# A change to a kernel

A Trainium2 kernel in Tile. Each change is traced through the code before it is run; then its result is given, and at the end why.

## The inputs

From the reference program:

~~~python
D_MODEL = 1024
BATCH = 1
SEQ = 512
DEPTH = 1
DEC_BATCH = 1
DEC_SEQ = 32
PAST_LEN = 128
CHUNK = 64
PLE_DIM = 256
M_HEADS = 4
M_INNER = 2 * D_MODEL
M_HD = M_INNER // M_HEADS
CONV_W = 4
H_EXPAND = 128
H_WIDTH = D_MODEL
H_HEADS = H_WIDTH // H_EXPAND
IN_SIZES = (M_INNER, M_INNER, M_INNER, M_HEADS, M_HEADS, H_WIDTH, H_WIDTH, H_WIDTH, H_WIDTH, D_MODEL, D_MODEL)
N_IN = 3 * M_INNER + 2 * M_HEADS + 4 * H_WIDTH + 2 * D_MODEL
EPS = 1e-6
kernel_name = 'mlstm_hgrn2_gated_stream_step'
_drawn_inputs = setup_inputs
def setup_inputs(seed: int = 0) -> dict:
    key = jax.random.key(seed)
    ks = jax.random.split(key, 32)
    nrm = lambda k, s, sc: jax.random.normal(k, s, jnp.float32) * sc
    return {
        'x_prompt': nrm(ks[0], (BATCH, SEQ, D_MODEL), 1.0),
        'x_sample': nrm(ks[1], (DEC_BATCH, DEC_SEQ, D_MODEL), 1.0),
        'state_conv': nrm(ks[2], (DEPTH, DEC_BATCH, CONV_W - 1, M_INNER), 1.0),
        'state_mlstm_C': nrm(ks[3], (DEPTH, DEC_BATCH, M_HEADS, M_HD, M_HD), 0.05),
        'state_mlstm_n': nrm(ks[4], (DEPTH, DEC_BATCH, M_HEADS, M_HD), 0.05),
        'state_mlstm_m': nrm(ks[5], (DEPTH, DEC_BATCH, M_HEADS), 1.0),
        'state_hgrn': nrm(ks[6], (DEPTH, DEC_BATCH, H_HEADS, H_EXPAND, H_EXPAND), 0.1),
        'p_prompt': nrm(ks[7], (DEPTH, BATCH, SEQ, PLE_DIM), 1.0),
        'p_sample': nrm(ks[8], (DEPTH, DEC_BATCH, DEC_SEQ, PLE_DIM), 1.0),
        'norm_g': 1.0 + nrm(ks[9], (DEPTH, D_MODEL), 0.1),
        'w_in': nrm(ks[10], (DEPTH, D_MODEL, N_IN), D_MODEL ** -0.5),
        'b_ig': nrm(ks[11], (DEPTH, M_HEADS), 0.1),
        'b_fg': jnp.linspace(3.0, 6.0, M_HEADS)[None, :] + nrm(ks[12], (DEPTH, M_HEADS), 0.1),
        'conv_w': nrm(ks[13], (DEPTH, CONV_W, M_INNER), CONV_W ** -0.5),
        'conv_b': nrm(ks[14], (DEPTH, M_INNER), 0.02),
        'w_qm': nrm(ks[15], (DEPTH, M_HEADS, M_HD, M_HD), M_HD ** -0.5),
        'w_km': nrm(ks[16], (DEPTH, M_HEADS, M_HD, M_HD), M_HD ** -0.5),
        'mnorm_g': 1.0 + nrm(ks[17], (DEPTH, M_INNER), 0.1),
        'm_skip': 1.0 + nrm(ks[18], (DEPTH, M_INNER), 0.1),
        'w_brm': nrm(ks[19], (DEPTH, M_INNER, D_MODEL), M_INNER ** -0.5),
        'hgrn_lb': nrm(ks[20], (DEPTH + 1, H_WIDTH), 0.1),
        'hnorm_g': 1.0 + nrm(ks[21], (DEPTH, H_WIDTH), 0.1),
        'w_brh': nrm(ks[22], (DEPTH, H_WIDTH, D_MODEL), H_WIDTH ** -0.5),
        'w_out': nrm(ks[23], (DEPTH, D_MODEL, D_MODEL), D_MODEL ** -0.5),
        'w_ple': nrm(ks[24], (DEPTH, PLE_DIM, D_MODEL), PLE_DIM ** -0.5),
        'w_pg': nrm(ks[25], (DEPTH, D_MODEL, D_MODEL), D_MODEL ** -0.5),
        'final_g': 1.0 + nrm(ks[26], (D_MODEL,), 0.1),
    }
def setup_inputs(seed=0):
    import zlib
    import numpy as np
    out = dict(_drawn_inputs(seed))
    spreads = {}
    factors = {'state_hgrn': 8.0, 'm_skip': 3.442}
    for name, (base, spread) in spreads.items():
        noise = np.random.default_rng([zlib.crc32(name.encode()), seed]).standard_normal(out[name].shape)
        drawn = base * np.exp(spread * noise) if base else spread * noise
        out[name] = __import__('jax').numpy.asarray(drawn.astype(out[name].dtype))
    for name, factor in factors.items():
        out[name] = (out[name] * factor).astype(out[name].dtype)
    return out
~~~

## The kernel

This version passes the check below. Parts that the changes do not touch are left out, as marked.

~~~python
from contextlib import ExitStack, nullcontext
import numpy as np
import concourse.bass as bass
import concourse.tile as tile
from concourse import mybir
from concourse._compat import with_exitstack
F32 = mybir.dt.float32
F32R = mybir.dt.float32r
I32 = mybir.dt.int32
U8 = mybir.dt.uint8
AF = mybir.ActivationFunctionType
ALU = mybir.AluOpType
P = 128
D = 1024
KD = D // P
NS = 32
NP = 512
T = NS + NP
# ... lines 19 to 21 left out
KH = HD // P
HH = 8
NB = NP // P
VW = HD + 4
VH = VW // 2
EPS = 1e-6
NEG = -1e30
# ... lines 29 to 38 stand in the diff
NPIECE = 5
AHEAD = 3
SCRATCH = 1024
RAWAHEAD = 4
WQ = 256
BRCONV = 2
EARLY = 8
# ... lines 46 to 52 stand in the diff
V_FG, V_CW, V_CB, V_MG, V_SK, V_LB, V_HG, V_CS, V_GV = 0, 8, 72, 88, 104, 120, 136, 144, 192
NV = 195
@with_exitstack
def hybrid_step(ctx: ExitStack, tc: tile.TileContext, a, o):
    nc = tc.nc
    V, S, G, PE = nc.vector, nc.scalar, nc.gpsimd, nc.tensor
    cp = ctx.enter_context(tc.tile_pool(name="cp", bufs=1))
    wp = ctx.enter_context(tc.tile_pool(name="wp", bufs=NPIECE))
    xp = ctx.enter_context(tc.tile_pool(name="xp", bufs=KD // 2))
    sp = ctx.enter_context(tc.tile_pool(name="sp", bufs=NSLOT))
    tp = ctx.enter_context(tc.tile_pool(name="tp", bufs=2))
    pa = ctx.enter_context(tc.tile_pool(name="pa", bufs=2, space=bass.MemoryType.PSUM))
    dr = ctx.enter_context(tc.tile_pool(name="dr", bufs=1, space=bass.MemoryType.DRAM))
    pd = ctx.enter_context(tc.tile_pool(name="pd", bufs=4, space=bass.MemoryType.PSUM))
    def slot(name, dt=F32):
# ... lines 68 to 73 stand in the diff
        return ap.rearrange("p (a b) -> p a b", a=2)
    def phalves(name):
        return [pd.tile([P, 512], F32, tag="h", name=f"{name}{b}") for b in range(2)]
    def half(b):
        return slice(b * TH, (b + 1) * TH)
    def paux(name):
        return pa.tile([P, 2, 512], F32, tag="a", name=name)
    def split(src, name):
        hi, lo = slot(name + "h", F32R), slot(name + "l", F32R)
        S.copy(hi[:, :T], src)
        V.tensor_tensor(lo[:, :T], src, hi[:, :T].bitcast(F32), ALU.subtract)
        return hi, lo
    def pair_tile(name, ring):
        t = xp.tile([P, 2 * T], F32R, tag=f"x{ring}", name=name)
        return t[:, :T], t[:, T:]
    def psplit(src, name, ring):
        hi, lo = pair_tile(name, ring)
        S.copy(hi, src)
        V.tensor_tensor(lo, src, hi.bitcast(F32), ALU.subtract)
        return hi, lo
    def raw_piece(src, name):
        raw = wp.tile([P, WP], F32, tag="wr", name=name, bufs=NRAW)
        nc.sync.dma_start(raw[:, : src.shape[-1]], src)
        return raw
    made = {}
    def split_piece(raw, name, cols=WP, chunk=WP, eng=V):
        hi = wp.tile([P, WP], F32R, tag="wh", name=name + "h")
        lo = wp.tile([P, WP], F32R, tag="wl", name=name + "l")
        for c in range(0, cols, chunk):
            c = slice(c, min(c + chunk, cols))
# ... lines 104 to 112 left out
    def dense(w, off, step, m, xs, name):
        both = phalves(name)
        n = len(xs)
        for k, (xh, xl) in enumerate(xs):
            for j, (x, xx) in enumerate(((0, xh), (0, xl), (1, xh))):
                for b in range(2):
                    PE.matmul(
                        both[b][:m, :TH],
                        part(w, off + k * step, m, x),
# ... lines 122 to 125 left out
        return [t[:m, :TH] for t in both]
    def rsqrt(y, v, p, n, iters=3):
        t = small("rsq_t", [P, 8], I32)
        u = small("rsq_u", [P, 8])
        V.tensor_scalar(t[:p, :n], v.bitcast(I32), 1, None, ALU.logical_shift_right)
        V.tensor_scalar(y.bitcast(I32), t[:p, :n], -1, 0x5F3759DF, ALU.mult, ALU.add)
        for _ in range(iters):
# ... lines 133 to 135 left out
    vec = cp.tile([P, NV], F32, name="vec")
    def pick(out, op, base, chan, step, keep, fill):
        G.memset(out, keep)
        G.affine_select(
            out=out, in_=out, compare_op=op, fill=fill, base=base, pattern=[[step, P]], channel_multiplier=chan
# ... lines 141 to 148 stand in the diff
    for k in range(KD - 2):
        load(k)
        if k == 3:
            nc.sync.dma_start(vec, a["vec"])
    gv = vec[:MH, V_GV : V_GV + 3]
    ident = cp.tile([P, P], F32, name="ident")
    pick(ident, ALU.not_equal, 0, 1, -1, 0.0, 1.0)
    ones = cp.tile([P, 2], F32, name="ones")
    G.memset(ones, 1.0)
    zero4 = cp.tile([P, 4], F32, name="zero4")
    G.memset(zero4, 0.0)
    one4 = cp.tile([P, 4], F32, name="one4")
    G.memset(one4, 0.0)
    G.memset(one4[:, 0:1], 1.0)
    def vcol(i):
        return vec[:, i : i + 1]
    def rms_cols(acc, blocks, name, pc=None):
        pc = pc or paux(name + "pc")
        n = len(blocks)
        st = small("rms_s", [P, 8])
        V.memset(st[:, :n], 1.0)
        for i, (t0, m) in enumerate(blocks):
            PE.matmul(pc[:m, 0, 2 * i : 2 * i + 2], acc[:, t0 : t0 + m], ones, start=True, stop=True)
# ... lines 172 to 194 left out
    def conv_in(ft, acc, raw):
        ub = conv_tile(ft)
        for b, places in enumerate(conv_parts(ub)):
            for d, c in places:
                if raw:
                    V.tensor_tensor(d, acc[b][:, c], rb[:, b * TH + c.start : b * TH + c.stop], ALU.mult)
                else:
                    S.copy(d, acc[b][:, c])
        return ub
    def conv_scale(ub):
        for d, c in ((slice(3, 35), slice(0, NS)), (slice(38, 550), slice(NS, T))):
# ... lines 206 to 209 left out
    def steps(both, w, ks, off=0, step=P, m=P):
        for k in ks:
            for j, (x, xx) in enumerate(((0, x0[k][0]), (0, x0[k][1]), (1, x0[k][0]))):
                for b in range(2):
                    PE.matmul(
                        both[b][:m, :TH],
                        part(w, off + k * step, m, x),
# ... lines 217 to 220 left out
    uo = cp.tile([P, 16, 2, 3], F32, name="uo")
    ya_d = dr.tile([KD, P, T], F32, name="ya_d")
    ya = []
    st8 = [dict(ub=[], cc=[], cs=[], vt=[], z=[]) for _ in range(MH)]
    cmask = cp.tile([P, P], F32, name="cmask")
    pick(cmask, ALU.is_ge, 0, -1, 1, 0.0, NEG)
    anti = cp.tile([P, P], F32, name="anti")
    pick(anti, ALU.not_equal, 1 - P, 1, 1, 0.0, 1.0)
    cmask3 = cp.tile([3 * NS, NS], F32, name="cmask3")
    vone = cp.tile([3 * NS, 4], F32, name="vone")
    for i in range(3):
# ... lines 232 to 240 stand in the diff
    one, other = half(0), half(1)
    def xf_sums(k):
        ring = f"x{int(k in (1, 2))}"
        h = xp.tile([P, 4, TH], F32R, tag=ring, name=f"xfh{k}")
        l = xp.tile([P, 4, TH], F32R, tag=ring, name=f"xfl{k}")
        u = cp.tile([P, T], F32, tag="lm", name=f"xu{k}")
        x11, x12 = u[:, one], u[:, other]
        x21, x22 = (tp.tile([P, TH], F32, tag="half", name=f"xv{k}{b}", bufs=3) for b in range(2))
        (h1, l1), (h2, l2) = ([t.bitcast(F32) for t in xs[i]] for i in (k, k + KD // 2))
        V.tensor_tensor(u, h1, l1, ALU.add)
        for b, t in enumerate((x21, x22)):
# ... lines 252 to 256 left out
        S.copy(h[:, :2], two(u))
        V.tensor_tensor(l[:, :2], two(u), h[:, :2].bitcast(F32), ALU.subtract)
        S.copy(h[:, 2], x21)
        V.tensor_tensor(l[:, 2], x21, h[:, 2].bitcast(F32), ALU.subtract)
        S.mul(h[:, 3], x22, -1.0)
# ... lines 262 to 264 left out
    class One:
        def __init__(self, key, unit, cut, then):
            self.key, self.unit, self.cut, self.then = key, unit, cut, then
            self.ps = None
        def raws(self):
            return [(self.unit, 0), (self.unit, 1)]
        def blocks(self, times):
            return [
                (
                    times[i],
                    [(self.unit, i // 2)] if i % 2 == 0 else [],
                    self.prepare(i // 2) if i % 2 == 0 else None,
                    self.run(i),
                    [self.key] if i == 3 else [],
                )
                for i in range(4)
            ]
        def prepare(self, i):
            def make(raw):
                if i == 0:
                    self.w = []
                self.w.append(split_piece(raw[self.unit, i], f"wi{self.unit}{i}"))
            return make
        def run(self, i):
            def go():
                if i == 0:
                    self.ps = phalves(f"d{self.unit}")
                halves = (slice(0, self.cut), slice(self.cut, T))
                for k in (2 * i, 2 * i + 1):
                    xh, xl = xs[k]
                    for j, (x, xx) in enumerate(((0, xh), (0, xl), (1, xh))):
                        for b, c in enumerate(halves):
                            PE.matmul(
                                self.ps[b][:, : c.stop - c.start],
                                part(self.w, k * P, P, x),
                                xx[:, c],
                                start=(k == 0 and j == 0),
                                stop=(k == KD - 1 and j == 2),
                            )
                    if k == KD - 1:
                        self.then(self.ps)
                    yield
            return go
# ... lines 308 to 316 stand in the diff
        def blocks(self, times):
            a, b = self.unit, self.other
            k = self.keys
            return [
                (times[0], [(a, 0)], self.make("a11"), self.run("a11", 0, True, self.after1), []),
                (times[1], [(b, 0), (b, 1)], self.make("s2"), self.run("s2", 0, False, self.after6), []),
                (times[2], [(a, 1)], self.make("a12"), self.run("a12", 1, True, self.after2), []),
                (times[3], [], self.make("s3"), self.run("s3", 0, False, self.after7), []),
                (times[4], [], self.make("s1"), self.run("s1", 1, True, self.after5), []),
                (times[5], [], self.make("a22"), self.run("a22", 0, False, self.after4), [k[1]]),
                (times[6], [], self.make("s4"), self.run("s4", 1, False, self.after3), [k[0]]),
            ]
        def make(self, form):
            def go(raw):
                a, b = self.unit, self.other
                q = self.sums
                def add(name, x, y):
                    q[name] = wp.tile([P, WP], F32, tag="wu", name=f"w{name}{a}", bufs=NSUM)
# ... lines 335 to 378 left out
        def put(self, i, b, ps, t, how):
            with tc.high_priority():
                for d, c in self.tiles[i][1][b]:
                    if how == "add":
                        V.tensor_tensor(d, ps[:, c], t[:, c], ALU.add)
                    elif how == "minus":
                        V.scalar_tensor_tensor(d, ps[:, c], -1.0, t[:, c], ALU.mult, ALU.subtract)
                    else:
                        S.mul(d, ps[:, c], -1.0)
# ... lines 388 to 391 left out
        def after7(self, ps):
            self.keep("t167", ps)
            if self.late is not None:
                self.put(1, 1, self.late, self.t["t167"], "minus")
        def after2(self, ps):
            self.put(0, 0, ps, self.t["t1"], "add")
        def after5(self, ps):
            if "t167" in self.t:
                self.put(1, 1, ps, self.t["t167"], "minus")
            else:
                self.late = ps
        def after4(self, ps):
            self.put(1, 0, ps, None, "flip")
            self.thens[1](self.tiles[1][0])
        def after3(self, ps):
            self.put(0, 1, ps, self.t["t16"], "add")
            self.thens[0](self.tiles[0][0])
    def pair(what, f, unit, dest, then):
# ... lines 410 to 429 stand in the diff
            self.order = [b for *_, b in sorted(order, key=lambda x: x[:3])]
            for i, b in enumerate(self.order):
                for key in b[4]:
                    self.when[key] = 2 * (i + 1)
            self.loads = [r for b in self.order for r in b[1]]
            self.raw, self.loaded, self.made = {}, 0, 0
            self.rest = self.steps()
        def prepare(self, upto):
            while self.made < min(upto, len(self.order)):
# ... lines 439 to 444 left out
                if b[2]:
                    with tc.issue_after(self.behind.ins) if self.behind is not None else nullcontext():
                        b[2](self.raw)
                self.made += 1
        def steps(self):
            for i, b in enumerate(self.order):
                self.prepare(i + 1 + AHEAD)
                yield from b[3]()
        def to(self, n):
            while self.done < n:
                next(self.rest, None)
                self.done += 1
# ... lines 457 to 487 left out
    def fill(h):
        def value(f, t):
            st8[h]["vt"][f] = t
# ... lines 491 to 521 left out
        ct = tp.tile([P, T + NS], F32, tag="bc", name="rst")
        rst = ct[:MH, :T]
        ct = tp.tile([P, T + NS], F32, tag="bc", name="d0")
        d0 = ct[:MH, :T]
        S.activation(fg, fg, AF.Identity, bias=gv[:, 1:2])
# ... lines 527 to 529 left out
        S.activation(e, e, AF.Ln, bias=1.0)
# ... lines 531 to 554 left out
        S.activation(em, em, AF.Exp, scale=-1.0)
# ... lines 556 to 589 left out
    def stage_decay(h):
        bc = tp.tile([P, T + NS], F32, tag="bc", name=f"bc{h}")
        nc.sync.dma_start(bc, nm_d[h : h + 1, :].to_broadcast([P, T + NS]))
        d01 = [slot(f"dm{h}0"), slot(f"dm{h}1")]
        d2 = slot(f"dm{h}2")
# ... lines 595 to 599 left out
        for j in range(NB):
            for i in range(j, NB):
                d = dj[j][:, (i - j) * P : (i - j + 1) * P]
                src = d if i == j else bc[:, NS + i * P : NS + (i + 1) * P]
                S.activation(d, src, AF.Exp, bias=col[:, combo[(j, i)], h : h + 1])
        decayed = S.activation(ds, ds, AF.Exp, bias=cols[:, 0, h : h + 1])
        wi = cp.tile([P, NS], F32, name=f"wi{h}")
        G.tensor_copy(wi, bc[:, T : T + NS])
        st8[h].update(dj=dj, ds=ds, wi=wi, decayed=decayed)
    def triple(src, name, after=None):
        t = small(name, [P, KH, 3, NS], bufs=1)
        for f in range(KH):
            with tc.issue_after(after.ins) if after is not None else nullcontext():
                last = G.tensor_copy(t[:, f], src[f][:, :NS].rearrange("p (o t) -> p o t", o=1).to_broadcast([P, 3, NS]))
        return t.rearrange("p f o t -> p f (o t)"), last
    def stage_k(h):
        cs = st8[h]["cs"]
        kf, ks = [], []
        for u in range(2):
            w = st8[h].pop("wk", None) or weight(a["w_km"][h, u], f"wk{h}{u}", eng=V if h else G)
            for f in range(2):
                acc = dense(w, f * P, 256, P, cs, f"k{h}{u}{f}")
                t = eslot(f"kf{h}{u}{f}")
                for b in range(2):
                    read = S.mul(t[:, half(b)], acc[b], HD**-0.5)
                if u == 0:
                    first = read
                kf.append(t)
                kh, kl = slot(f"kh{h}{u}{f}", F32R), slot(f"kl{h}{u}{f}", F32R)
                S.copy(kh[:, :NP], t[:, NS:T])
                V.tensor_tensor(kl[:, :NP], t[:, NS:T], kh[:, :NP].bitcast(F32), ALU.subtract)
                ks.append((kh, kl))
        ksm, copied = triple(kf, "ksm")
        st8[h].update(kf=kf, ks=ks, ksm=ksm, copied=copied)
        return first
    def stage_q(h, u):
        t = st8[h]
        if u == 0:
            t.update(qs=[], qf=small("qf", [P, KH * NS]), qw=small("qw", [P, KH, 2, NS], F32R))
        w = t.pop("wq", None) or weight(a["w_qm"][h, u], f"wq{h}{u}")
# ... lines 640 to 646 stand in the diff
                    read = S.copy(qh[:, half(b)], acc[b])
                    low = V.tensor_tensor(ql[:, half(b)], acc[b], qh[:, half(b)].bitcast(F32), ALU.subtract)
            t["qs"].append((qh, ql))
        if u:
            with tc.issue_after(read.ins):
                S.activation(small("silu", [1, 2]), ident[:1, :2], AF.Silu)
        return low
    def stage_scores(h):
        dj, ds, wi, ks, ksm, qs, qf, qw = (st8[h][k] for k in ("dj", "ds", "wi", "ks", "ksm", "qs", "qf", "qw"))
        for i in range(KH):
            qt = small("qt", [P, NS])
            G.tensor_tensor(qt, qf[:, i * NS : (i + 1) * NS], wi, ALU.mult)
            G.tensor_copy(qw[:, i, 0], qt)
            G.tensor_tensor(qw[:, i, 1], qt, qw[:, i, 0].bitcast(F32), ALU.subtract)
        sh2, sl2 = slot(f"sh2{h}", F32R), slot(f"sl2{h}", F32R)
        st = []
        for j in range(NB):
            pn = paux(f"sc{h}{j}")
            n = NP - j * P
            for f in range(KH):
                for i, (x, y) in enumerate(((0, 0), (0, 1), (1, 0))):
                    PE.matmul(
                        pn[:, 0, :n],
# ... lines 670 to 684 left out
        pn = paux(f"scs{h}")
# ... lines 686 to 699 left out
    def memory(h, f, kw, vv, pool=paux):
        pn = pool(f"C{h}{f}")
        pn = pn if isinstance(pn, list) else [pn[:, 0], pn[:, 1]]
# ... lines 703 to 719 left out
        yield
    kv_d = dr.tile([2 * NB, 2, P, VW], F32, name="kv_d")
    def mchain(h, pump):
        t = st8[h]
        kf, ksm, wi = t["kf"], t["ksm"], t["wi"]
        kw = []
        for b in range(NB):
            yield 4 if h else 1
            pt = paux(f"kt{h}{b}")
            for f in range(KH):
                PE.transpose(pt[:, 0, f * P : (f + 1) * P], kf[f][:, NS + b * P : NS + (b + 1) * P], ident)
            kh, kl = slot(f"kwh{h}{b}", F32R), slot(f"kwl{h}{b}", F32R)
            wc = col[:, 10 + b, h : h + 1]
            with tc.high_priority():
                S.mul(kh[:, :HD], pt[:, 0, :], wc)
                V.scalar_tensor_tensor(kl[:, :HD], pt[:, 0, :], wc, kh[:, :HD].bitcast(F32), ALU.mult, ALU.subtract)
            kw.append((kh, kl))
        yield 4 if h else 1
        pt = paux(f"kts{h}")
        for f in range(KH):
            PE.transpose(pt[: 3 * NS, 0, f * P : (f + 1) * P], ksm[:, f], ident)
        kws = small("kws", [3 * NS, HD], F32R, bufs=1)
        wc = cols[:, 1, h : h + 1]
        with tc.high_priority():
            S.mul(kws, pt[: 3 * NS, 0, :], wc)
            lo = slice(2 * NS, 3 * NS)
            V.scalar_tensor_tensor(kws[lo], pt[lo, 0, :], wc[lo], kws[lo].bitcast(F32), ALU.mult, ALU.subtract)
        c0 = [eslot(f"c0{h}{f}") for f in range(KH)]
# ... lines 748 to 755 stand in the diff
            return ch, cl
        if h:
            yield max(0, max(pump.when["v", f] for f in range(KH)) - pump.done)
        vt = t["vt"]
        vv = []
        for b in range(NB):
            yield 1
            pt = paux(f"vt{h}{b}")
            for f in range(KH):
                PE.transpose(pt[:, 0, f * P : (f + 1) * P], vt[f][:, NS + b * P : NS + (b + 1) * P], ident)
            vh, vl = slot(f"vh{h}{b}", F32R), slot(f"vl{h}{b}", F32R)
            with tc.high_priority():
                S.copy(vh[:, :HD], pt[:, 0, :])
                V.tensor_tensor(vl[:, :HD], pt[:, 0, :], vh[:, :HD].bitcast(F32), ALU.subtract)
            G.tensor_copy(vh[:, HD:VW], one4)
            G.tensor_copy(vl[:, HD:VW], zero4)
            vv.append((vh, vl))
        yield 1
        pt = paux(f"vts{h}")
# ... lines 775 to 777 left out
        vs = small("vs", [3 * NS, VW], F32R, bufs=1)
        with tc.high_priority():
            S.copy(vs[:, :HD], pt[: 3 * NS, 0, :])
        G.tensor_copy(vs[:, HD:VW], vone)
        lo = slice(NS, 2 * NS)
        with tc.high_priority():
            low = V.tensor_tensor(vs[lo, :HD], pt[lo, 0, :], vs[lo, :HD].bitcast(F32), ALU.subtract)
# ... lines 785 to 790 left out
        def new_memory(f, g):
            pn = pd.tile([P, 512], F32, tag="h", name=f"Cs{h}{f}{g}")
# ... lines 793 to 811 left out
        den = small("den", [P, NB + 1])
        emc = small("emc", [P, NB + 1])
# ... lines 814 to 825 left out
        def sample():
            pn = paux(f"nm{h}{NB}")
            for f in range(KH):
                ch, cl = olds[f]
                last = f == KH - 1
# ... lines 831 to 851 left out
        for i in range(NB):
            if i == NB - 1:
                ysm = sample()
            pn = paux(f"nm{h}{i}")
# ... lines 856 to 893 left out
        hs = []
# ... lines 895 to 910 left out
    def stage_br(h):
        hs = st8[h]["hs"]
        for u in range(4):
            w = weight(a["w_brm"][h, u], f"wbm{h}{u}")
            for f in range(2):
                y = eslot(f"y{h}{u}{f}")[:, :T]
                if h:
                    nc.sync.dma_start(y, ya_d[u * 2 + f])
                acc = dense(w, f * P, 256, P, hs, f"ya{h}{u}{f}")
                for b in range(2):
                    if h == 0:
                        S.copy(y[:, half(b)], acc[b])
# ... lines 923 to 929 left out
    lb, lc = cp.tile([P, HH], F32, name="lb"), cp.tile([P, HH], F32, name="lc")
    def hgrn_bounds(decayed):
        l0, l1 = vec[:, V_LB : V_LB + HH], vec[:, V_LB + HH : V_LB + 2 * HH]
        lm, le = small("lbm", [P, HH]), small("lbe", [P, 2, HH])
# ... lines 934 to 938 left out
        def rest():
            V.tensor_tensor(lm, le[:, 0, :], le[:, 1, :], ALU.add)
            V.reciprocal(lm, lm)
            V.tensor_tensor(lb, le[:, 0, :], lm, ALU.mult)
            V.tensor_tensor(lc, le[:, 1, :], lm, ALU.mult)
        return rest
# ... lines 945 to 950 stand in the diff
                sxt.rearrange("p (o t) -> p o t", o=1).to_broadcast([P, 2, P]),
                float(c),
# ... lines 953 to 959 stand in the diff
        V.memset(warm, 0.0)
        wps = paux("warm")
        for _ in range(WARM):
            PE.matmul(wps[:, 0, :P], warm, warm, start=True, stop=True)
        acc = [phalves("u0"), phalves("u1")]
        pc = paux("r0pc")
        u2 = paux("u2")
        acc.append([u2[:, 0], u2[:, 1]])
# ... lines 968 to 970 left out
        for k in range(KD):
            t = xt[k]
            hi, lo = pair_tile(f"x0{k}", k // (KD // 2))
            g = t[:, T : T + 1]
            S.mul(hi, t[:, :T], g)
            V.scalar_tensor_tensor(lo, t[:, :T], g, hi.bitcast(F32), ALU.mult, ALU.subtract)
            x0.append((hi, lo))
            wf[k].append(split_piece(wf[k][0], f"wf{k}", NF * P))
# ... lines 979 to 981 left out
            sqk = slot(f"r0q{k}")[:, :T]
            if k not in (0, 2):
                S.activation(sqk, t[:, :T], AF.Square)
            else:
                G.tensor_tensor(sqk, t[:, :T], t[:, :T], ALU.mult)
            sq.append(sqk)
# ... lines 988 to 1062 left out
        def silu():
            f = len(cc)
            cc.append(conv_silu(f, cv[f]))
            hi, lo = slot(f"cs{f}h", F32R), slot(f"cs{f}l", F32R)
            S.copy(hi[:, :T], cc[f][:, :T])
            cs.append((hi, lo))
        def silu_low(f):
            hi, lo = cs[f]
# ... lines 1071 to 1086 left out
        for _ in range(GATED):
            next(gates)
    with tc.manual_schedule(engines={mybir.EngineType.PE}):
        for h in range(MH):
            if h:
                stage_decay(h)
            else:
                values_out()
                st8[0].update(vt=vt, cc=cc, cs=cs)
                pump = Pump(fill(0))
                pump.to(EARLY)
            stage_k(h)
            if h == 0:
                st8[0]["wq"] = weight(a["w_qm"][0, 0], "wq00")
                with tc.issue_after(made["wq001"][0].ins), tc.issue_after(made["wk011"][1].ins):
                    *_, (nm_d, *rows) = gates
# ... lines 1103 to 1108 left out
            if h == 0:
                pump.behind = low
            else:
                pump = Pump(fill(h))
                pump.to(2)
# ... lines 1114 to 1119 left out
            pump.run(mchain(h, pump))
            pump.end()
            if h < MH - 1:
                last = stage_br(h)
            if h == 0:
                with tc.issue_after(last.ins):
                    lmask = level_masks()
    nc.scalar.dma_start(o["u"], uo)
# ... lines 1128 to 1161 stand in the diff
            )
        def value(h, t):
            hs[h]["ii"] = t
        def gate(h, t):
            S.activation(t[:, :T], t[:, :T], AF.Silu)
            hs[h]["gg"] = t
        def merge_a(f, t):
            S.activation(t[:, :T], t[:, :T], AF.Sigmoid)
            y = slot(f"ya{f}")[:, :T]
            nc.sync.dma_start(y, ya_d[f])
            V.tensor_tensor(y, y, t[:, :T], ALU.mult)
            yas[f] = y
        def merge_b(f, t):
# ... lines 1175 to 1197 stand in the diff
        for li, c in enumerate(LEVELS):
            smp = c < NS
            n = HB if smp else NA
            km = tp.tile([P, NA], F32, tag="vs", name=f"km{h}{c}", bufs=1)
            S.copy(
# ... lines 1203 to 1209 stand in the diff
                    pn[:, 0, b * P : (b + 1) * P],
                    km[:, b * P : (b + 1) * P],
                    view(qq, b * P, ((2 * c, P // (2 * c)), (HB + c, 2), (1, c))),
                    start=True,
                    stop=True,
                )
# ... lines 1216 to 1255 stand in the diff
            G.tensor_tensor(
                aa[:, j],
                at[:, :NA].rearrange("p (b t) -> p b t", b=2),
                tri[:, j : j + 1, :].to_broadcast([P, 2, P]),
# ... lines 1260 to 1265 stand in the diff
        G.memset(kit, 0.0)
# ... lines 1267 to 1280 stand in the diff
            PE.matmul(pu[:, 0, c], kt[:, c], it[:, c], start=True, stop=True)
        PE.matmul(pu[:, 1, :P], kts, its, start=True, stop=True)
        sb = tf
        S.copy(sb[:, :P], pu[:, 0, :P])
        for b, ti in ((1, 0), (2, 2), (3, 3)):
            V.scalar_tensor_tensor(
                sb[:, b * P : (b + 1) * P],
                sb[:, (b - 1) * P : b * P],
                told[:, ti : ti + 1],
                pu[:, 0, b * P : (b + 1) * P],
                ALU.mult,
                ALU.add,
            )
        nc.sync.dma_start(o["Sp"][h], sb[:, (NB - 1) * P : NP])
# ... lines 1295 to 1301 stand in the diff
            PE.matmul(po[:, 0, d], aa[:, j, i, :], it[:, d], start=True, stop=(b == 0))
            if b:
# ... lines 1304 to 1316 stand in the diff
        for b in range(NB):
            S.activation(osq, ov[:, b * P : (b + 1) * P], AF.Square, accum_out=hv[:, b : b + 1])
# ... lines 1319 to 1332 stand in the diff
        for b, (_, _, j) in enumerate(chunks):
            PE.transpose(pt[:, 0, b * P : (b + 1) * P], ov[:, b * P : (b + 1) * P], ident if j else anti)
        PE.transpose(pt[:, 1, :P], osb, anti)
        g = vcol(V_HG + h)
        ob = slot(f"ob{h}")
        V.scalar_tensor_tensor(ob[:, NS:T], pt[:, 0, :], g, gg[:, NS:T], ALU.mult, ALU.mult)
        V.scalar_tensor_tensor(ob[:, :NS], pt[:, 1, P - NS : P], g, gg[:, :NS], ALU.mult, ALU.mult)
        obf.append(ob)
        hs[h].clear()
# ... lines 1342 to 1353 stand in the diff
    for k in range(2):
        t = slot(f"p{k}")
        nc.sync.dma_start(t[:, :T], a["pT"][k])
        ps_.append(split(t[:, :T], f"ps{k}"))
    def ple_units(n):
        for f in range(len(ple), len(ple) + n):
            w = weight(a["w_ple"][f], f"wple{f}", cols=2 * P)
            acc = dense(w, 0, P, P, ps_, f"ple{f}")
            t = eslot(f"pleo{f}")
            for b in range(2):
                S.copy(t[:, half(b)], acc[b])
            ple.append(t)
    obs = [psplit(t[:, :T], f"os{h}", h // (KD // 2)) for h, t in enumerate(obf)]
    ple_units(2)
    ys = xs
    for f in range(KD):
        w = weight(a["w_brh"][f], f"wbh{f}")
        acc = dense(w, 0, P, P, obs, f"yb{f}")
# ... lines 1372 to 1376 left out
        S.copy(yh, t[:, :T])
# ... lines 1378 to 1380 left out
    for f in range(KD):
        t = slot(f"h1{f}")
        nc.sync.dma_start(t[:, :T], a["xT"][f, :, :T])
        w = weight(a["w_out"][f], f"wo{f}")
        acc = dense(w, 0, P, P, ys, f"o{f}")
        for b in range(2):
            V.tensor_tensor(t[:, half(b)], acc[b], t[:, half(b)], ALU.add)
        h1.append(t)
        h1s.append(psplit(t[:, :T], f"h1{f}", f // (KD // 2)))
# ... lines 1390 to 1392 left out
    def pg_unit(b, f):
        c = slice(b * TH, (b + 1) * TH)
# ... lines 1395 to 1425 left out
    with tc.manual_schedule(engines={mybir.EngineType.PE}):
# ... lines 1427 to 1438 left out
        rest = memories()
        for _ in range(TAIL[0]):
            next(rest)
        r = rms_cols(squares[1], blocks, "r11")
        for _ in range(TAIL[1]):
            next(rest)
        norm_out(1, norm_bcast(1, r))
        for _ in rest:
# ... lines 1447 to 1454 left out
def kernel(**inputs):
# ... lines 1456 to 1496 left out
    outs = {
# ... lines 1498 to 1525 left out
~~~

## The check

Each version is built for the chip and then run in the instruction-level simulator with its race detector on. The run must end, and the outputs must be finite and agree with the reference within bounds. A version can fail by a data race, a semaphore race, a deadlock, NaN or inf, wrong values, a read of memory that it has not written, or a refusal by the build. The simulator fills memory that was never written with NaN and refuses most reads of bytes that still belong to an earlier tile. Tile gives a tile its slot at its first write; tiles of one tag take their slots in the order in which the code first writes them, while other ready work may be reordered; a deadlock over slots is found when the kernel is built. The race detector takes semaphore waits and drains, with what follows from them, as order. Queue order serves between TensorE's matmuls and transposes, except in the row-tile case below; on another engine it does not order a compute instruction's write after an earlier compute instruction's read, whatever the distance. It also counts as data races, when nothing orders them, two engines on one PSUM bank and 32-partition quadrant, reads included; two matmuls from different row tiles of one tiling mode into one bank and quadrant; and two Pool instructions in which different Q7 cores both read or both write the same 16 partitions, the cores being counted from each operand's start partition. A wait on an engine's compute instruction covers its earlier compute instructions. Most reads of SBUF or PSUM bytes last written under another tensor's name are refused, padding included.

## Change 1, to the kernel above

~~~diff
--- before.py
+++ after.py
@@ -29,10 +29,10 @@
 HB = NP // 2 + NS
 LEVELS = (1, 2, 4, 8, 16, 32, 64)
 GAP = 20
-STEPS = (2, 3, 3, 3, 3, 3, 3)
+STEPS = (4, 4, 4, 4, 4, 4, 4)
 SLOT = 550
 NSLOT = 26
-NEVAC = 12
+NEVAC = 8
 WP = 512
 NRAW = 8
 NSUM = 4
@@ -46,7 +46,7 @@
 WARM = 8
 U3AT = 1
 GATED = 2
-LASTBR = 2
+TAILS = {0: 1, 1: 1, 2: 1, 4: 1}
 WSPLIT = 256
 U5, U7, U4, U6 = range(4)
 TAIL = (5, 4)
@@ -68,6 +68,8 @@
         return sp.tile([P, SLOT], dt, tag="s", name=name)
     def eslot(name, dt=F32):
         return sp.tile([P, SLOT], dt, tag="e", name=name, bufs=NEVAC)
+    def epair(name, dt=F32):
+        return sp.tile([P, 2, SLOT], dt, tag="ee", name=name, bufs=2)
     def small(name, shape, dt=F32, bufs=2, tag=None):
         return tp.tile(shape, dt, tag=tag or name, name=name, bufs=bufs)
     def two(ap):
@@ -141,8 +143,11 @@
         )
     NF = 3
     xt, wf = [], []
+    early = []
     def load(k):
-        t = eslot(f"x{k}")
+        if k % 2 == 0 and k < 4:
+            early.append(epair(f"x{k}"))
+        t = early[k // 2][:, k % 2] if k < 4 else eslot(f"x{k}")
         nc.sync.dma_start(t[:, : T + 1], a["xT"][k])
         xt.append(t)
         wf.append([raw_piece(a["w_first"][k], f"wf{k}r")])
@@ -232,9 +237,10 @@
         G.tensor_copy(cmask3[i * NS : (i + 1) * NS], cmask[:NS, :NS])
         G.tensor_copy(vone[i * NS : (i + 1) * NS], (one4, zero4, one4)[i][:NS])
     tri = cp.tile([P, 2, P], F32, name="tri")
-    pick(tri[:, 0, :], ALU.is_gt, 0, 1, -1, 1.0, 0.0)
+    pick(tri[:, 0, :], ALU.is_ge, 0, 1, -1, 1.0, 0.0)
     pick(tri[:, 1, :], ALU.is_gt, 0, -1, 1, 1.0, 0.0)
     sxt = cp.tile([P, P], F32, name="sxt")
+    dmask = cp.tile([P, HB], U8, name="dmask")
     def masks():
         t = cp.tile([P, T], F32, tag="lm", name="lmask")
         return t[:, :T].bitcast(U8)[:, : len(LEVELS) * HB].rearrange("p (l t) -> p l t", l=len(LEVELS))
@@ -308,9 +314,9 @@
     def plain(t):
         return t, tuple(((t[:, b * TH : (b + 1) * TH], slice(0, TH)),) for b in range(2))
     class Two:
-        def __init__(self, outs, woven=False):
+        def __init__(self, outs, solo=False):
             self.keys, (self.unit, self.other), self.dests, self.thens = zip(*outs)
-            self.sums, self.w, self.t, self.late, self.woven = {}, {}, {}, None, woven
+            self.sums, self.w, self.t, self.late, self.solo = {}, {}, {}, None, solo
         def raws(self):
             a, b = self.unit, self.other
             return [(a, 0), (b, 0), (b, 1), (a, 1)]
@@ -410,20 +416,19 @@
         return Two(
             [((what, f + i), unit + i, lambda f=f + i: dest(f), lambda t, f=f + i: then(f, t)) for i in range(2)]
         )
-    ALONE, HEAD, NEXT, WOVEN, WITHIN = (0, 1, 2, 3), (0, 3, 1, 6, 5, 9, 11), (0, 3, 5, 6, 8, 9, 11), (0, 3, 1, 7, 5, 9, 10), (2, 4, 6, 8)
+    ALONE, HEAD, NEXT = (0, 1, 2, 3), (0, 3, 1, 6, 5, 9, 11), (0, 3, 5, 6, 8, 9, 11)
     class Pump:
         def __init__(self, todo):
             self.done, self.when, self.behind = 0, {}, None
             order, base = [], 0
             for n, e in enumerate(todo):
                 last = todo[n - 1] if n else None
-                woven = isinstance(last, Two) and last.woven
                 if isinstance(e, One):
-                    times, length = (WITHIN, 11) if woven else (ALONE, 4)
-                elif e.woven:
-                    times, length = WOVEN, 0
+                    times, length = ALONE, 4
+                elif e.solo:
+                    times, length = HEAD, 12
                 else:
-                    times, length = NEXT if isinstance(last, Two) else HEAD, 7
+                    times, length = NEXT if isinstance(last, Two) and not last.solo else HEAD, 7
                 for i, b in enumerate(e.blocks(times)):
                     order.append((base + b[0], n, i, b))
                 base += length
@@ -640,7 +645,13 @@
         for f in range(2):
             acc = dense(w, f * P, 256, P, t["cs"], f"q{h}{u}{f}")
             i = u * 2 + f
-            qh, ql = [eslot(f"q{n}{h}{i}", F32R) for n in "hl"] if h else pair_tile(f"q{i}", 1)
+            if h == 0:
+                qh, ql = pair_tile(f"q{i}", 1)
+            elif i < 2:
+                qhl = epair(f"q{h}{i}", F32R)
+                qh, ql = qhl[:, 0], qhl[:, 1]
+            else:
+                qh, ql = [eslot(f"q{n}{h}{i}", F32R) for n in "hl"]
             S.copy(t["qf"][:, i * NS : (i + 1) * NS], acc[0][:, :NS])
             for b in range(2):
                 with tc.high_priority():
@@ -748,8 +759,11 @@
         for f in range(KH):
             nc.sync.dma_start(c0[f][:, :VW], a["C0"][h, f])
         def old(f):
-            new = eslot if f < 2 else slot
-            ch, cl = new(f"c0h{h}{f}", F32R), new(f"c0l{h}{f}", F32R)
+            if f < 2:
+                chl = epair(f"c0p{h}{f}", F32R)
+                ch, cl = chl[:, 0], chl[:, 1]
+            else:
+                ch, cl = slot(f"c0h{h}{f}", F32R), slot(f"c0l{h}{f}", F32R)
             with tc.high_priority():
                 S.copy(ch[:, :VW], c0[f][:, :VW])
                 V.tensor_tensor(cl[:, :VW], c0[f][:, :VW], ch[:, :VW].bitcast(F32), ALU.subtract)
@@ -945,6 +959,16 @@
     def level_masks():
         lmask = masks()
         nc.sync.dma_start(sxt, a["sxt"])
+        G.memset(dmask, 0.0)
+        V.tensor_scalar(
+            dmask[:, : 2 * P].rearrange("p (b t) -> p b t", b=2),
+            sxt.rearrange("p (o t) -> p o t", o=1).to_broadcast([P, 2, P]),
+            0.0,
+            None,
+            ALU.is_equal,
+        )
+        V.tensor_scalar(dmask[:NS, 2 * P :], sxt[:NS, :NS], 0.0, None, ALU.is_equal)
+        G.memset(lmask[:, :, 2 * P :], 0.0)
         for i, c in enumerate(LEVELS):
             V.tensor_scalar(
                 lmask[:, i, : 2 * P].rearrange("p (b t) -> p b t", b=2),
@@ -953,7 +977,7 @@
                 None,
                 ALU.is_ge,
             )
-            V.tensor_scalar(lmask[:, i, 2 * P :], sxt[:, :NS], float(c), None, ALU.is_ge)
+            V.tensor_scalar(lmask[:NS, i, 2 * P :], sxt[:NS, :NS], float(c), None, ALU.is_ge)
         return lmask
     with tc.manual_schedule(engines={mybir.EngineType.Activation, mybir.EngineType.DVE, mybir.EngineType.PE}):
         warm = small("warm", [P, P], bufs=1, tag="vsm")
@@ -1128,34 +1152,29 @@
     NA = NP // 2
     def unrev(t):
         return t[:, HB - 1 :: -1]
-    def view(t, off, dims):
-        base = t[:, 0:T]
+    def view(t, off, dims, n=T):
+        base = t[:, 0:n]
         return bass.AP(base.tensor, base.offset + off, [list(base.ap[0])] + [list(d) for d in dims])
     chunks = ((slice(P, 2 * P), 1, 0), (slice(0, P), 0, 0), (slice(HB, HB + P), 0, 1), (slice(HB + P, T), 1, 1))
     csmp, wide = slice(NA, HB), slice(NA, NA + P)
     hs = [dict() for _ in range(HH)]
     gbs, yas = [None] * KD, [None] * KD
     def units():
-        def forget(h, acc):
+        def forget(h, t):
             lbc, lcc = lb[:, h : h + 1], lc[:, h : h + 1]
-            tf, kk = eslot(f"tf{h}"), eslot(f"hk{h}")
-            S.activation(unrev(tf), acc[0][:, :HB], AF.Sigmoid)
-            S.activation(tf[:, HB:T], acc[1][:, :NA], AF.Sigmoid)
-            S.activation(unrev(kk), acc[0][:, :HB], AF.Sigmoid, scale=-1.0)
-            S.activation(kk[:, HB:T], acc[1][:, :NA], AF.Sigmoid, scale=-1.0)
-            S.activation(tf[:, :T], tf[:, :T], AF.Identity, scale=lcc, bias=lbc)
+            kq = epair(f"hkq{h}")
+            kk = kq[:, 0]
+            S.activation(kk[:, :T], t[:, :T], AF.Sigmoid, scale=-1.0)
             S.mul(kk[:, :T], kk[:, :T], lcc)
-            hs[h].update(tf=tf, kk=kk)
-        def query(h, acc):
-            tf, kk = hs[h]["tf"], hs[h]["kk"]
-            q0, qq, kq = eslot(f"q0{h}"), slot(f"hq{h}"), slot(f"kq{h}")
-            S.activation(unrev(q0), acc[0][:, :HB], AF.Silu)
-            S.activation(q0[:, HB:T], acc[1][:, :NA], AF.Silu)
-            V.tensor_tensor(qq[:, :T], q0[:, :T], tf[:, :T], ALU.mult)
-            V.tensor_tensor(kq[:, :T], q0[:, :T], kk[:, :T], ALU.mult)
-            hs[h].update(q0=q0, qq=qq, kq=kq)
-        def value_tile(h):
-            t = eslot(f"hi{h}")
+            S.activation(t[:, :T], t[:, :T], AF.Sigmoid)
+            S.activation(t[:, :T], t[:, :T], AF.Identity, scale=lcc, bias=lbc)
+            hs[h].update(tf=t, kk=kk, kq=kq)
+        def query(h, t):
+            qq = hs[h]["kq"][:, 1]
+            S.activation(t[:, :T], t[:, :T], AF.Silu)
+            V.tensor_tensor(qq[:, :T], t[:, :T], hs[h]["tf"][:, :T], ALU.mult)
+            hs[h].update(q0=t, qq=qq)
+        def turned(t):
             return t, (
                 ((t[:, HB - 1 : HB - 1 - TH : -1], slice(0, TH)),),
                 ((t[:, HB - 1 - TH :: -1], slice(0, HB - TH)), (t[:, HB:T], slice(HB - TH, TH))),
@@ -1175,23 +1194,29 @@
             S.activation(t[:, :T], t[:, :T], AF.Sigmoid)
             gbs[f] = t
         for h in range(HH):
-            yield One(("f", h), 56 + h, HB, lambda acc, h=h: forget(h, acc))
-            yield One(("q", h), 48 + h, HB, lambda acc, h=h: query(h, acc))
+            yield Two(
+                [
+                    (("q", h), 48 + h, lambda h=h: turned(slot(f"hq{h}")), lambda t, h=h: query(h, t)),
+                    (("f", h), 56 + h, lambda h=h: turned(eslot(f"tf{h}")), lambda t, h=h: forget(h, t)),
+                ],
+                h == 0,
+            )
             yield Two(
                 [
                     (("g", h), 72 + h, lambda h=h: plain(eslot(f"hg{h}")), lambda t, h=h: gate(h, t)),
-                    (("i", h), 64 + h, lambda h=h: value_tile(h), lambda t, h=h: value(h, t)),
-                ],
-                h < HH - 1,
+                    (("i", h), 64 + h, lambda h=h: turned(eslot(f"hi{h}")), lambda t, h=h: value(h, t)),
+                ]
             )
         for f in range(0, KD, 2):
             yield pair("ga", f, 80 + f, lambda f: plain(eslot(f"ga{f}")), merge_a)
             yield pair("gb", f, 88 + f, lambda f: plain(eslot(f"gb{f}")), merge_b)
+    diag = small("diag", [P, 2, P], bufs=1, tag="ksm")
+    G.memset(diag, 0.0)
     def chain(h):
-        tf, kk, q0, qq, kq, ii = (hs[h][k] for k in ("tf", "kk", "q0", "qq", "kq", "ii"))
+        tf, kk, q0, qq, kq = (hs[h][k] for k in ("tf", "kk", "q0", "qq", "kq"))
+        rest = tail(h - 1) if h else None
         at = tp.tile([P, NA + P], F32, tag="bc", name=f"at{h}")
         G.memset(at, 0.0)
-        dg = small("dg", [P, 5])
         told = tf[:, :T]
         ttmp, base = q0, 0
         tsmp = None
@@ -1203,7 +1228,19 @@
                 km.rearrange("p (n j c) -> p n j c", j=2, c=c),
                 view(kk, HB, ((2 * c, NA // (2 * c)), (c - HB, 2), (1, c))),
             )
-            yield STEPS[li]
+            if li == 0:
+                yield 2
+                pn = paux(f"pd{h}")
+                for j in range(2):
+                    for b in range(2):
+                        x = slice(j * HB + b * P, j * HB + (b + 1) * P)
+                        PE.matmul(pn[:, j, b * P : (b + 1) * P], kk[:, x], q0[:, x], start=True, stop=True)
+                PE.matmul(pn[:, 0, NA:HB], kk[:, wide], q0[:, csmp], start=True, stop=True)
+                V.copy_predicated(at[:, :HB], dmask, pn[:, 0, :HB])
+                V.copy_predicated(diag.rearrange("p b t -> p (b t)"), dmask[:, :NA], pn[:, 1, :NA])
+                yield STEPS[li] - 2
+            else:
+                yield STEPS[li]
             pn = paux(f"pl{h}{c}")
             for b in range(2):
                 PE.matmul(
@@ -1216,40 +1253,29 @@
             if smp:
                 PE.matmul(pn[:, 0, NA:HB], kk[:, wide], qq[:, csmp], start=True, stop=True)
             nb, na = n // (2 * c), NA // (2 * c)
-            tb = told[:, : 2 * nb].rearrange("p (n t) -> p n t", t=2)
-            ta = told[:, told.shape[-1] - 2 * na :].rearrange("p (n t) -> p n t", t=2)
             tn = ttmp[:, base : base + nb + na]
-            sides = ((tb, 0, nb, 1, 0), (ta, HB, na, 0, nb))
-            for x, far in ((kk, True), (qq, False)):
-                for t, lo, m, first, _ in sides:
-                    i = first if far else 1 - first
-                    xv = x[:, lo : lo + 2 * c * m].rearrange("p (n t c) -> p n t c", t=2, c=c)
-                    V.tensor_tensor(
-                        xv[:, :, i, :], xv[:, :, i, :], t[:, :, 1 - i : 2 - i].to_broadcast([P, m, c]), ALU.mult
-                    )
-            if told.shape[-1] == 2 * (nb + na):
+            old = told.shape[-1]
+            sides = ((0, nb, 1, 0, 0), (HB, na, 0, old - 2 * na, nb))
+            for lo, m, first, to, _ in sides:
+                x = view(kq.rearrange("p x t -> p (x t)"), lo + first * c, ((SLOT + (c if first == 0 else -c), 2), (2 * c, m), (1, c)))
+                t = view(told, to + 1 - first, ((1 if first else -1, 2), (2, m), (0, c)), old)
+                V.tensor_tensor(x, x, t, ALU.mult)
+            if old == 2 * (nb + na):
                 t = told.rearrange("p (n t) -> p n t", t=2)
                 V.tensor_tensor(tn, t[:, :, 0], t[:, :, 1], ALU.mult)
             else:
-                for t, _, m, _, o_ in sides:
+                for _, m, _, to, o_ in sides:
+                    t = told[:, to : to + 2 * m].rearrange("p (n t) -> p n t", t=2)
                     V.tensor_tensor(tn[:, o_ : o_ + m], t[:, :, 0], t[:, :, 1], ALU.mult)
-            V.copy_predicated(at[:, :NA], lmask[:, li, :NA], pn[:, 0, :NA])
-            if smp:
-                V.copy_predicated(at[:NS, NA:HB], lmask[:NS, li, NA:HB], pn[:NS, 0, NA:HB])
+            V.copy_predicated(at[:, :n], lmask[:, li, :n], pn[:, 0, :n])
             base += nb + na
             if c == NS // 2:
                 tsmp = tn[:, nb - 1 : nb]
             told = tn
-            if li == 0:
-                yield 1
-                pn = paux(f"pd{h}")
-                for b, (c_, _, _) in enumerate(chunks):
-                    PE.matmul(pn[:, 0, 2 * b : 2 * b + 2], kq[:, c_], ones, start=True, stop=True)
-                PE.matmul(pn[:, 0, 2 * NB : 2 * NB + 2], kq[:, wide], ones, start=True, stop=True)
-                V.tensor_copy(dg[:, :NB], pn[:, 0, 0 : 2 * NB : 2])
-                V.tensor_copy(dg[:NS, NB : NB + 1], pn[:NS, 0, 2 * NB : 2 * NB + 1])
-            if li == 2 and h:
-                yield 1
+            if rest is not None and li in TAILS:
+                for _ in range(TAILS[li]):
+                    next(rest)
+            if li == len(LEVELS) - 1 and h:
                 finish(h - 1)
         aa = tp.tile([P, 2, 2, P], F32, tag="kws", name=f"aa{h}", bufs=1)
         for j in range(2):
@@ -1260,6 +1286,10 @@
                 ALU.mult,
             )
         G.tensor_tensor(at[:NS, NA:HB], at[:NS, NA:HB], tri[:NS, 0, :NS], ALU.mult)
+        G.tensor_tensor(aa[:, 1], aa[:, 1], diag, ALU.add)
+        hs[h].update(at=at, aa=aa, told=told, tsmp=tsmp)
+    def tail(h):
+        tf, kk, qq, ii, at, aa, told, tsmp = (hs[h][k] for k in ("tf", "kk", "qq", "ii", "at", "aa", "told", "tsmp"))
         kt, it = kk[:, :NP], ii[:, :NP]
         kit = small("kit", [P, 2, P], tag="qw")
         kts, its = kit[:, 0], kit[:, 1]
@@ -1267,14 +1297,13 @@
         s0 = small("s0", [P, P], tag="qf")
         nc.sync.dma_start(s0, a["S0"][h])
         for n, src, dst, dss in ((0, ii, it, its), (1, kk, kt, kts)):
-            yield n
             pt = paux(f"ht{h}")
             for b, (c, _, _) in enumerate(chunks):
                 PE.transpose(pt[:, 0, b * P : (b + 1) * P], src[:, c], ident)
             PE.transpose(pt[:NS, 1, :P], src[:, csmp], ident)
             S.copy(dst, pt[:, 0, :])
             S.copy(dss[:NS], pt[:NS, 1, :P])
-        yield 3
+            yield 1
         pu = paux(f"su{h}")
         for b in range(NB):
             c = slice(b * P, (b + 1) * P)
@@ -1295,7 +1324,7 @@
         sn = small("sn", [P, P], bufs=1)
         V.scalar_tensor_tensor(sn, s0, tsmp, pu[:, 1, :P], ALU.mult, ALU.add)
         nc.sync.dma_start(o["Ss"][h], sn)
-        yield 2
+        yield 1
         po = paux(f"ho{h}")
         for b, (c, i, j) in enumerate(chunks):
             d = slice(b * P, (b + 1) * P)
@@ -1304,13 +1333,11 @@
                 PE.matmul(po[:, 0, d], qq[:, c], sb[:, (b - 1) * P : b * P], start=False, stop=True)
         PE.matmul(po[:, 1, :P], at[:, wide], its, start=True, stop=False)
         PE.matmul(po[:, 1, :P], qq[:, wide], s0, start=False, stop=True)
-        ov = kq
+        ov = slot(f"ov{h}")
         osb = small("osb", [P, P])
         G.memset(osb, 0.0)
-        for b in range(NB):
-            d = slice(b * P, (b + 1) * P)
-            V.scalar_tensor_tensor(ov[:, d], it[:, d], dg[:, b : b + 1], po[:, 0, d], ALU.mult, ALU.add)
-        V.scalar_tensor_tensor(osb[:NS], its[:NS], dg[:NS, 4:5], po[:NS, 1, :P], ALU.mult, ALU.add)
+        S.copy(ov[:, :NP], po[:, 0, :])
+        S.copy(osb[:NS], po[:NS, 1, :P])
         hv, hr = small("hv", [P, 5]), small("hr", [P, 5])
         V.memset(hv, 1.0)
         osq = small("osq", [P, P], bufs=1, tag="vsm")
@@ -1319,14 +1346,11 @@
         S.activation(osq[:NS], osb[:NS], AF.Square, accum_out=hv[:NS, NB : NB + 1])
         V.tensor_scalar(hv, hv, 1.0 / P, EPS, ALU.mult, ALU.add)
         rsqrt(hr, hv, P, 5)
-        V.tensor_tensor(
-            ov[:, :NP].rearrange("p (b e) -> p b e", b=NB),
-            ov[:, :NP].rearrange("p (b e) -> p b e", b=NB),
-            hr[:, :NB].rearrange("p (b o) -> p b o", o=1).to_broadcast([P, NB, P]),
-            ALU.mult,
-        )
-        V.tensor_scalar(osb[:NS], osb[:NS], hr[:NS, NB : NB + 1], None, ALU.mult)
+        for b in range(NB):
+            S.mul(ov[:, b * P : (b + 1) * P], ov[:, b * P : (b + 1) * P], hr[:, b : b + 1])
+        S.mul(osb[:NS], osb[:NS], hr[:NS, NB : NB + 1])
         hs[h].update(ov=ov, osb=osb)
+        yield 1
     def finish(h):
         ov, osb, gg = (hs[h][k] for k in ("ov", "osb", "gg"))
         pt = paux(f"hoT{h}")
@@ -1342,12 +1366,13 @@
     obf = []
     with tc.manual_schedule(engines={mybir.EngineType.PE}):
         pump = Pump(list(units()))
-        pump.to(8 * LASTBR)
+        pump.to(14)
         stage_br(MH - 1)
         for h in range(HH):
-            pump.to(pump.when["i", h])
+            pump.to(pump.when["q", h])
             pump.run(chain(h))
-        pump.to(pump.done + 16)
+        for i, _ in enumerate(tail(HH - 1)):
+            pump.to(pump.done + (2, 2, 4, 12)[i])
         finish(HH - 1)
         pump.end()
     ps_, ple = [], []
~~~

### Trace

**Step 1. The hunks.**
- Constants: `STEPS` all 4; `NEVAC` (slots of tag "e") 12 to 8; `TAILS` replaces `LASTBR`.
- `epair`: new tag "ee", `[P, 2, 550]` fp32, 2 slots. `load` puts x0 to x3 there.
- `tri[:, 0]` becomes `is_ge`; new `dmask` `[P, 288]` U8.
- `Two`, `Pump`: `woven` gives way to `solo`; `One` leaves the HGRN units.
- `stage_q`: for h>0, i<2 uses "ee". `old(f)`: f<2 uses "ee".
- `level_masks`: fills `dmask`, zeroes the sample columns, writes NS rows only.
- `view` gains `n`; `forget`, `query`, `turned`, and units of `Two` pairs.
- `chain`: `pd` matmuls, `diag` (tag "ksm"), one scaling op per side, tail of h-1 inside.
- `tail`: split off; `ov` in its own slot; S ops for the outputs.
- Driver: `pump.to(14)`, `when["q", h]`, tail of head 7 run separately.

**Step 2. Space.** Four "e" slots leave, 4·550·4 = 8800 bytes; "ee" adds 2·2·550·4 = 8800. `dmask` adds 288 bytes plus padding, and `dg` leaves. `diag` needs 1024 bytes under "ksm", whose earlier tile is 4·3·32·4 = 1536. Growth is small.

**Step 3. Are the masks fully written?** `G.memset(dmask, 0.0)` covers all 128 partitions; the V op then writes 256 columns, and rows below 32 of the last 32. `G.memset(lmask[:, :, 2 * P :], 0.0)` covers sample rows 32 and up. Hence `V.copy_predicated(at[:, :n], lmask[:, li, :n], pn[:, 0, :n])` cannot disturb rows 32 to 127 of the sample columns. The bytes of `pn` are all written: `kk[:, wide]` has 128 columns, so its matmul fills 128 partitions. For c≥32, n = 256 and no sample column is read.

**Step 4. The diagonal.** `pd` gives bank 0 columns 0:256 (j=0) and 256:288 (sample), and bank 1 columns 0:256 (j=1). Slices for j=1 start at HB = 288 and end at 544, matching `chunks`. The j=0 diagonal goes through `at` and survives `is_ge`; j=1 is strict in `tri`, then `diag` is added. `diag` is zeroed once and only its diagonal rewritten. `pd` reads `kk` and `q0` before the level-0 multiply and before `tn` overwrites `q0`. Values agree with the old `dg` route.

**Step 5. The joined scaling.** With c=1, side 0: lo=0, first=1, offset 1, step 550-1 to `qq`; so `kk` odd blocks and `qq` even blocks. `told` starts at 0, step +1: `kk` gets entry 0 and `qq` entry 1, as `1 - i` did. Side 1: first=0, offset 288, step 551, `told` from `to`+1, step -1. Its last x element is 288+551+254 = 1093, below 1100. Middle trip c=8: 18+16=34, old 68, equal. At c=32 old is 17, m=4 each, `to` = 0 and 9, right for a 9+8 layout. Last, c=64: old 8, m=2 each. `base` ends at 539, below 544. Three free dimensions stay inside the 3-D pattern of `s3s3d3_tt`.

**Step 6. Does "ee" hold for mLSTM?** For h≥1 two q pairs fill both slots, then `old(0)` and `old(1)` want two more. Are the q pairs free by then? The old code put 8 q tiles, 4 `c0` and 4 split tiles through 12 "e" slots, and `old` needed slots back before `sample`; the sample query lives in `qw`. That count works only if the q tiles end with the scores. The readers of `olds` in `sample` are left out, but this fits.

**Step 7. The HGRN pump.** A head is two `Two`s, 14 blocks, 28 steps; seven levels of 4 give 28. `solo` makes head 0's q/f blocks end at 14, equal to `pump.to(14)`. `k[1]` (f) is put before `k[0]` (q), so `forget` precedes `query` and `tf` exists. `tail(h-1)` is pumped at li 0, 1, 2, 4 with four yields, so its reads of `aa`, `qq` and `tf` are written before `aa(h)`, and before `forget(h+1)` near the end of the chain. "ee" holds hkq for h-1 and h, then h+1 after release. "bc" holds two `at`. Tag "e" in `chain(h)` holds tf, hg, hi of h-1 and h, plus tf of h+1: seven of eight, with hg and hi of h+1 later. No cycle appears there.

**Step 8. The other users of "e" after the heads.** Where else does 12 to 8 bite? Run the end by hand. `pair("gb", f, 88 + f, lambda f: plain(eslot(f"gb{f}")), merge_b)` gives gb0 to gb7, eight tiles of tag "e". `merge_b` ends with `gbs[f] = t`, so each tile must last until its branch value is known. The loop making that value, `acc = dense(w, 0, P, P, obs, f"yb{f}")`, comes after `pump.end()`. Its merging lines are partly left out, but `gbs[f]` can only be combined with `yb{f}` there. So after `pump.end()` all eight slots belong to gb0 to gb7; the ga tiles end in `merge_a`.

**Step 9. What asks next.** Before the yb loop stands `ple_units(2)`, with `t = eslot(f"pleo{f}")` and `S.copy(t[:, half(b)], acc[b])`. pleo0 is a ninth live tile. Under 12 slots the total was 8+2 = 10; under 8 it must await the release of a gb tile, which waits for yb.

**Step 10. Can reordered work get round it?** PE is no longer in a manual block here, so yb0 might overtake the blocked copy. Its matmuls need `phalves("yb0")`, two slots of PSUM tag "h", which has `bufs=4`. In code order that tag goes to ple0 (2 slots) and ple1 (2 slots). Both can run their matmuls, but the readers that free them are the copies into pleo0 and pleo1. The loop is:
- pleo0 waits for a gb release;
- that release waits for a yb result;
- yb0's first write waits for an "h" slot;
- that slot waits for the copy into pleo0.

First writes follow code order within a tag, so yb0 cannot take "h" slots ahead of ple0 and ple1. The cycle closes on every schedule.

**Step 11. Weighing.** Masks, diagonal, scaling views and the chain/tail split hold up on the printed lines. The slot cycle at `ple_units(2)` is certain from printed counts (8 gb tiles in `NEVAC = 8`, 4 "h" slots) and is found when the kernel is built, ahead of any simulated race or wrong value. What could overturn it is only an unseen line freeing a gb tile before yb. The forecast is a deadlock over slots.

Verdict before the run: it deadlocks (chance of passing: 10 in 100).

### Result

The version deadlocked.

~~~text
DeadlockException: Deadlock detected!
Tile stat_6231 (needed by I-6234, InstMemset from kernel.py::828) is waiting for a slot of tag 'stat' (without tag= or offset=, a tile's tag is its name) of pool 'tp' (bufs=2); all of that tag's slots are held by stat_1997, stat_4096.
Tile den_6232 (needed by I-6235, InstMemset from kernel.py::829) is waiting for a slot of tag 'den' (without tag= or offset=, a tile's tag is its name) of pool 'tp' (bufs=2); all of that tag's slots are held by den_1998, den_4097.
Tile emc_6233 (needed by I-6236, InstMemset from kernel.py::830) is waiting for a slot of tag 'emc' (without tag= or offset=, a tile's tag is its name) of pool 'tp' (bufs=2); all of that tag's slots are held by emc_1999, emc_4098.
Tile hv_10770 (needed by I-10772, InstMemset from kernel.py::1342) is waiting for a slot of tag 'hv' (without tag= or offset=, a tile's tag is its name) of pool 'tp' (bufs=2); all of that tag's slots are held by hv_10305, hv_9840.
Tile osb_10766 (needed by I-10767, InstMemset from kernel.py::1338) is waiting for a slot of tag 'osb' (without tag= or offset=, a tile's tag is its name) of pool 'tp' (bufs=2); all of that tag's slots are held by osb_10301, osb_9836.
Tile kf011_1233 (needed by I-1234, InstActivation from kernel.py::629) is waiting for a slot of tag 'e' of pool 'sp' (bufs=8); all of that tag's slots are held by kf000_1122, kf001_1155, kf010_1200, vt0_740, vt1_833, vt2_906, vt3_1008, z00_1093.
Tile bc2_5090 (needed by I-5091, InstDMACopy from kernel.py::597) is waiting for a slot of tag 'bc' of pool 'tp' (bufs=2); all of that tag's slots are held by bc0_1364, bc1_2955.
Tile wi351h_2175 (needed by I-2177, InstTensorCopy from kernel.py::106) is waiting for a slot of tag 'wh' of pool 'wp' (bufs=5); all of that tag's slots are held by wi330h_1047, wi331h_1077, wi340h_1640, wi341h_1715, wi350h_1833.
[cut]
~~~

## Trying a fix

The telling line of the cut message is tag 'e' (bufs=8): kf011 waits while vt0 to vt3, z00 and kf000, kf001, kf010 hold all eight. `NEVAC = 8` set it off. Head 0 keeps four value tiles, `pump.to(EARLY)` writes z00, then `stage_k` writes four kf tiles: nine. The kf tiles end only with `mchain`'s transposes, which follow in manual PE order; the stat, den, emc, osb, hv, bc and wh lines likely follow from this. Two "ee" slots are idle there, x0 to x3 being past and head 0's q tiles lying in `pair_tile`. Two pairs for head 0's kf restore the room without added space. The same slip is at `pleo`: gb0 to gb7 fill "e" before `ple_units(2)`. Pairs for pleo0 to pleo3 mend that.

~~~diff
--- before.py
+++ after.py
@@ -623,7 +623,8 @@
         for u in range(2):
             w = st8[h].pop("wk", None) or weight(a["w_km"][h, u], f"wk{h}{u}", eng=V if h else G)
+            kfp = None if h else epair(f"kf{h}{u}")
             for f in range(2):
                 acc = dense(w, f * P, 256, P, cs, f"k{h}{u}{f}")
-                t = eslot(f"kf{h}{u}{f}")
+                t = eslot(f"kf{h}{u}{f}") if h else kfp[:, f]
                 for b in range(2):
                     read = S.mul(t[:, half(b)], acc[b], HD**-0.5)
@@ -1376,5 +1377,5 @@
         finish(HH - 1)
         pump.end()
-    ps_, ple = [], []
+    ps_, ple, plep = [], [], []
     for k in range(2):
         t = slot(f"p{k}")
@@ -1385,5 +1386,7 @@
             w = weight(a["w_ple"][f], f"wple{f}", cols=2 * P)
             acc = dense(w, 0, P, P, ps_, f"ple{f}")
-            t = eslot(f"pleo{f}")
+            if f < 4 and f % 2 == 0:
+                plep.append(epair(f"pleo{f}"))
+            t = plep[f // 2][:, f % 2] if f < 4 else eslot(f"pleo{f}")
             for b in range(2):
                 S.copy(t[:, half(b)], acc[b])
~~~

Head 0 then needs vt0 to vt3 and its z tiles, later also its c0 tiles, in "e", with kf in "ee" until the transposes, before `old(0)` and `old(1)` ask for pairs. At the end gb takes eight "e" slots and pleo0 to pleo3 two "ee" slots that the heads have left. Space does not grow. The risk is in later heads, where v, z and c0 now share eight slots and the left-out order of `fill` decides, and in left-out users of "e" near the end. Chance of passing: 66 in 100.

The patched version passed the check.

The run confirms that the patched version builds and passes; it was not run on a chip. The patch cures the fault for the check and keeps `NEVAC = 8`. It gives up separate release: two kf or pleo tiles now free one pair together. That `pump.to(EARLY)` writes z00 rests on left-out lines of `fill`, and the `pleo` jam on left-out merging lines; no run tested either hunk alone.

## Why change 1 failed

The rule is that a first write waits for a free slot of its tag, and a slot frees only after its tile's last access, read or write; the notes above and the build's message give the first half. A ring cannot advance when every slot is held by a tile whose last reader must itself wait, through engine order or data, for the blocked first write. Here, for the kf and vt tiles, the readers are transposes in `mchain`, which stand behind the `stage_scores(0)` matmuls in manual PE order, and those matmuls need kf011. Before the change, 12 "e" slots had room for the nine tiles live in `stage_k(0)` with three to spare.

On a chip. The build stops while the instructions are being ordered, so no program exists and nothing reaches a chip.

The trace in hindsight. The verdict was right, but by a cause that the printed message does not name: steps 8 to 10 blamed `pleo0` behind gb0 to gb7. Step 6 counted "ee" and `old` but never the "e" tiles of `stage_k(0)`. Step 11's "certain" `ple_units(2)` cycle rests partly on left-out merging lines; the patched version puts pleo0 to pleo3 in "ee", so no run shows that cycle alone. That the vt tiles and `z00` draw on tag "e" is not visible in the printed code, since the body of `values_out` and the units of `fill` are left out; the message shows it. Step 7's "No cycle appears there", for the heads, is not contradicted by the patched version.

To carry over. When a pool tag loses slots, count its live tiles at every place that draws on the tag, the early stages first, and include tiles that later work must still read. Where they outnumber the slots, ask whether the reader that would free a slot can run before the blocked write.
